# A change to a kernel

A Trainium2 kernel in raw Bass. Each change is traced through the code before it is run; then its result is given, and at the end why.

## The inputs

From the reference program:

~~~python
D_MODEL = 1024
BATCH = 1
SEQ = 256
DEPTH = 2
CTX_LEN = 256
GRID_W = 64
N_HEADS = 8
HEAD_DIM = 64
ATT_W = N_HEADS * HEAD_DIM
WIN_ROWS = 8
WIN_COLS = 16
HY_W = 512
HY_ORDER = 2
HY_SHORT = 3
HY_EMB = 33
HY_BANDS = (HY_EMB - 1) // 2
HY_FILT = 64
HY_DECAY_TARGET = 1e-2
HY_FAST_PCT = 0.3
HY_SLOW_PCT = 1.5
HY_MAX_DECAY = math.log(HY_DECAY_TARGET) / HY_FAST_PCT
HY_MIN_DECAY = math.log(HY_DECAY_TARGET) / HY_SLOW_PCT
HY_DECAY_SHIFT = 0.05
PROJ_W = 3 * ATT_W + 3 * HY_W + 2 * D_MODEL
D_FF = 2816
N_EXPERTS = 8
TOP_K = 2
N_DENSE = (DEPTH + 1) // 2
N_MOE = DEPTH // 2
N_MOD = 6
EPS = 1e-6
kernel_name = "hybrid_na_hyena_moe_dit_block"
_drawn_inputs = setup_inputs
def setup_inputs(seed: int = 0) -> dict:
    key = jax.random.key(seed)
    ks = jax.random.split(key, 32)
    f32 = jnp.float32
    def nrm(k, shape, s):
        return s * jax.random.normal(k, shape, f32)
    D = D_MODEL
    return {
        'x': nrm(ks[0], (BATCH, SEQ, D), 1.0),
        'c': nrm(ks[1], (BATCH, D), 1.0),
        'ctx': nrm(ks[2], (BATCH, CTX_LEN, D), 1.0),
        'c_ctx': nrm(ks[3], (D,), 1.0),
        'w_mod': nrm(ks[4], (DEPTH, D, N_MOD * D), 0.5 * D ** -0.5),
        'b_mod': nrm(ks[5], (DEPTH, N_MOD * D), 0.02),
        'norm1_g': 1.0 + nrm(ks[6], (DEPTH, D), 0.02),
        'norm2_g': 1.0 + nrm(ks[7], (DEPTH, D), 0.02),
        'w_in': nrm(ks[8], (DEPTH, D, PROJ_W), D ** -0.5),
        'rpb': nrm(ks[9], (DEPTH, N_HEADS, 2 * WIN_ROWS - 1, 2 * WIN_COLS - 1), 0.1),
        'hy_conv_w': nrm(ks[10], (DEPTH, HY_SHORT, 3 * HY_W), HY_SHORT ** -0.5),
        'hy_conv_b': nrm(ks[11], (DEPTH, 3 * HY_W), 0.02),
        'hy_w1': nrm(ks[12], (DEPTH, HY_EMB, HY_FILT), HY_EMB ** -0.5),
        'hy_b1': nrm(ks[13], (DEPTH, HY_FILT), 0.1),
        'hy_w2': nrm(ks[14], (DEPTH, HY_FILT, HY_FILT), HY_FILT ** -0.5),
        'hy_b2': nrm(ks[15], (DEPTH, HY_FILT), 0.1),
        'hy_w3': nrm(ks[16], (DEPTH, HY_FILT, HY_ORDER * HY_W), 0.05 * HY_FILT ** -0.5),
        'hy_freq': 1.0 + nrm(ks[17], (DEPTH, 2, HY_FILT), 0.02),
        'hy_bias': nrm(ks[18], (DEPTH, HY_ORDER, HY_W), 0.5),
        'w_pa': nrm(ks[19], (DEPTH, ATT_W, D), ATT_W ** -0.5),
        'w_pb': nrm(ks[20], (DEPTH, HY_W, D), HY_W ** -0.5),
        'w_o': nrm(ks[21], (DEPTH, D, D), D ** -0.5),
        'ffn_w1': nrm(ks[22], (N_DENSE, D, D_FF), D ** -0.5),
        'ffn_w3': nrm(ks[23], (N_DENSE, D, D_FF), D ** -0.5),
        'ffn_w2': nrm(ks[24], (N_DENSE, D_FF, D), D_FF ** -0.5),
        'moe_router': nrm(ks[25], (N_MOE, D, N_EXPERTS), D ** -0.5),
        'moe_w1': nrm(ks[26], (N_MOE, N_EXPERTS, D, D_FF), D ** -0.5),
        'moe_w3': nrm(ks[27], (N_MOE, N_EXPERTS, D, D_FF), D ** -0.5),
        'moe_w2': nrm(ks[28], (N_MOE, N_EXPERTS, D_FF, D), D_FF ** -0.5),
        'final_g': 1.0 + nrm(ks[29], (D,), 0.02),
    }
def setup_inputs(seed=0):
    import zlib
    import numpy as np
    out = dict(_drawn_inputs(seed))
    spreads = {}
    factors = {'norm1_g': 6.966,
     'norm2_g': 15.917,
     'rpb': 48.185,
     'hy_conv_b': 8.0,
     'hy_b1': 3.435,
     'hy_b2': 2.899,
     'hy_freq': 8.0,
     'final_g': 8.87}
    for name, (base, spread) in spreads.items():
        noise = np.random.default_rng([zlib.crc32(name.encode()), seed]).standard_normal(out[name].shape)
        drawn = base * np.exp(spread * noise) if base else spread * noise
        out[name] = __import__('jax').numpy.asarray(drawn.astype(out[name].dtype))
    for name, factor in factors.items():
        out[name] = (out[name] * factor).astype(out[name].dtype)
    return out
~~~

## The kernel

This version passes the check below. Parts that the changes do not touch are left out, as marked.

~~~python
import math
from contextlib import ExitStack
import numpy as np
import concourse.bass as bass
from concourse import mybir
F32 = mybir.dt.float32
R32 = mybir.dt.float32r
U32 = mybir.dt.uint32
ALU = mybir.AluOpType
ACT = mybir.ActivationFunctionType
AX = mybir.AxisListType.X
P = 128
D = 1024
DK = D // P
L = 256
TOK = 2 * L
# ... lines 17 to 19 left out
HEADS, HD = 8, 64
GRID, WIN = 64, 16
# ... lines 22 to 24 left out
NE = 8
BLK = 256
# ... lines 27 to 32 left out
NEG = -1e30
# ... lines 34 to 40 stand in the diff
SMALL_AT = {name: sum(c for _, c in SMALL[:i]) for i, (name, _) in enumerate(SMALL)}
N_SMALL = sum(c for _, c in SMALL)
POS_AT, FW1_AT, FW2_AT, FB_AT, N_MLP = 0, 256, 384, 448, 452
MOD_U, U_U, QKV_U, MERGE_U, WO_U, UP_U, DOWN_U = 24, 6, 6, 16, 4, 22, 16
MRING = 4
MCH = 48
MTRIPS = MOD_U // MRING
MODB, MTB = 4, 5
# ... lines 49 to 51 left out
SHIFT1, SCALE1, GATE1, SHIFT2, SCALE2, GATE2 = range(6)
# ... lines 53 to 57 left out
CAP, GRP = 96, 32
# ... lines 59 to 65 left out
SHORT = (1, 4, 7)
LONG_FROM = len(SHORT)
GATHERS = ((0, 1), (2, 3, 4), (5, 6, 7))
GATHER_STEPS = (4, 8, 8)
# ... lines 70 to 92 left out
def build(nc, t, out):
    base, n_units = unit_bases()
    top = ExitStack()
    with top:
        def sem(name):
            return top.enter_context(nc.semaphore(name))
# ... lines 99 to 107 left out
        X = sb(top, "x_residual", [P, DK, TOK])
# ... lines 109 to 114 left out
        ident = part_of("ident")
# ... lines 116 to 122 left out
        place_key, place_at, short_from = part_of("place_key"), part_of("place_at"), part_of("short_from")
        router = part_of("moe_router", "p (k e) -> p k e", k=DK)
        ones = sb(top, "ones", [P, P])
        eps = sb(top, "eps", [P, 1])
        unused = sb(top, "unused", [P, 1])
        svec = sb(top, "svec", [P, DK, P // MRING])
        mod = sb(top, "modulation", [P, 2 * MCH, 2])
        na1 = sb(top, "norm1_scale", [P, DK, 2])
        na2 = sb(top, "norm2_scale", [P, DK, 2])
        rs = sb(top, "rms", [P, TOK])
        mrow = rs[:, 0:BLK]
        sq = sb(top, "squares", [P, 2, TOK])
        act1 = sb(top, "filter_act", [P, L + 1])
        lone = sb(top, "lone_taps", [P, 8])
        PS = top.enter_context(nc.psum_tensor("psum", [P, 8, 512], F32))
        st = ExitStack()
        raw = sb(st, "raw_units", [P, 2, 2048])
        WH = sb(st, "units_hi", [P, 2, 2048], R32)
        WL = sb(st, "units_lo", [P, 2, 2048], R32)
        m1 = ExitStack()
        mring = sb(m1, "mod_units", [P, MRING, 2048])
# ... lines 144 to 148 left out
        HL = sb(st, "h_lo", [P, DK, TOK], R32)
# ... lines 150 to 167 left out
        def mod_rows(l, i):
            return mrow if l or 2 <= i < LATE_TRIP else mrow0[:]
# ... lines 170 to 193 left out
        bias = place("att_bias", 52, [P, HEADS, 6 * GRID])
        mask = place("att_mask", 64, [P, 6 * GRID])
        S = place("scores", 75, [P, 2, TOK])
# ... lines 197 to 203 left out
        MH = place("merged_hi", 51, [P, DK, TOK], R32)
        ML = place("merged_lo", 67, [P, DK, TOK], R32)
        part = place("hyena_part", 28, [P, DK, TOK])
# ... lines 207 to 214 left out
        def at(name, kb, shape, dt=F32):
            with ExitStack() as here:
                if kb:
                    sb(here, "gap_" + name, [P, int(kb * 256)])
                return sb(here, name, shape, dt)
        ering = [at(f"expert_units{n}", kb, [P, 2048]) for n, kb in enumerate(SLOTS_KB)]
        HTH = at("moe_h_tokens_hi", 32, [P, 2, D], R32)
        HTL = at("moe_h_tokens_lo", 40, [P, 2, D], R32)
        tri = at("before", 124, [P, P])
        iot = at("iota", 124.5, [P, ROUNDS * CAP])
        logits = at("logits", 126.5, [P, 2, NE])
# ... lines 226 to 230 left out
        msk = at("chosen", 127.0625, [P, 2, NE])
        wex = at("expert_weight", 127.125, [P, 2, NE])
        over = at("overflow", 127.1875, [P, NE])
        overi = at("overflow_flag", 127.25, [P, NE], mybir.dt.int32)
        rank = at("rank", 127.3125, [P, 2, NE])
# ... lines 236 to 242 stand in the diff
        gate_rows = at("gate2_rows", 141.5, [P, D])
        final_rows = at("final_rows", 145.5, [P, D])
# ... lines 245 to 253 left out
        key = at("place_keys", 162.0, [P, NE])
        place_of = at("places", 162.03125, [P, NE])
        order_f = at("expert_order_f", 162.0625, [P, NE])
        order_i = at("expert_order", 162.09375, [P, NE], mybir.dt.int32)
        rank_at = at("rank_by_place", 162.125, [P, 2, NE])
        late = at("rank_is_late", 162.1875, [P, 2, NE])
# ... lines 260 to 265 stand in the diff
        consts_in = sem("consts_in")
# ... lines 267 to 273 left out
        unit_done = sem("unit_done")
        evac = sem("evac")
# ... lines 276 to 282 left out
        md_pe = sem("md_pe")
        md_row, md_tr, md_out = sem("md_row"), sem("md_turn"), sem("md_out")
        setup_done = sem("setup_done")
        f_pe, f_po, f_ac, f_dv = (sem("f_" + s) for s in ("pe", "po", "ac", "dv"))
        n_sq, n_pe, n_rt = sem("n_sq"), sem("n_pe"), sem("n_rt")
        n_add = sem("n_add")
        n_t, n_hi, n_lo = sem("n_t"), sem("n_hi"), sem("n_lo")
# ... lines 290 to 302 left out
        o_ready = sem("o_ready")
# ... lines 304 to 309 stand in the diff
        p_sel = sem("p_sel")
        e_in = [sem(f"e_in{n}") for n in range(RING)]
        e_use, e_silu, e_mid, e_t = (sem("e_" + s) for s in ("use", "silu", "mid", "turned"))
        z_d, e_y = sem("z_down"), sem("e_out")
        y_gated, y_high, y_low, sc_pe, sc_ev = (sem("scatter_" + s) for s in ("gated", "hi", "lo", "pe", "ev"))
        x_pe, x_act, x_dve, gate_ready = (sem("x_" + s) for s in ("turned", "act", "dve", "gate_diag"))
        p_tr, p_selT = sem("p_tr"), sem("p_selT")
        rows_sent, row_ready, final_in = (sem("row_" + s) for s in ("sent", "index", "final"))
        row_in = [[sem(f"row_in{c_}{j_}") for j_ in range(2)] for c_ in range(2)]
        t_sq, t_sum, t_bias, t_root = (sem("t_" + s) for s in ("sq", "sum", "bias", "root"))
        g_pe, g_act, g_dve = (sem("g_" + s) for s in ("pe", "act", "dve"))
# ... lines 321 to 330 left out
        evb, n = [{}, {}], 0
# ... lines 332 to 337 left out
        att_steps = [[(qc, h) for qc in range(2 * l, 4) for h in range(HEADS)] for l in range(2)]
# ... lines 339 to 345 stand in the diff
            return sq[:, it % 2, 0:L] if q else scaled[:, k, s * L:(s + 1) * L]
# ... lines 347 to 366 left out
        def gather_steps_before(g, i):
            return sum(GATHER_STEPS) * g + sum(GATHER_STEPS[:i])
        def gather_out(i, j):
# ... lines 370 to 381 stand in the diff
            return PS[:, 0, :].rearrange("p (j t) -> p j t", j=2) if l else PS[:, 0:2, :]
# ... lines 383 to 397 left out
            def load(u, s, dst, src):
                sp.dma_start(dst, src).then_inc(raw_in[s], 16)
# ... lines 400 to 507 left out
        def _(pool):
            def load(dst, src, s):
                pool.dma_start(dst, src).then_inc(s, 16)
# ... lines 511 to 528 left out
            for l in range(2):
# ... lines 530 to 548 left out
                for k in range(1, pooled[2 * l + 1]):
                    square_add(2 * l + 1, k)
# ... lines 551 to 558 stand in the diff
                    pool.indirect_dma_start(to[:, c, :], None, expert_rows,
                                            bass.IndirectOffsetOnAxis(ap=row_i[:, 2 * c + j:2 * c + j + 1], axis=0)).then_inc(row_in[c][j], 16)
        @block.scalar
        def _(act):
            A = nc.scalar.activation
# ... lines 564 to 579 left out
            def norm_square(q, k):
                c0 = norm_c0[q]
                if 2 <= k < pooled[q] + 2:
                    act.wait_ge(n_add, adds_before[q] + max(1, k - 2))
                elif 8 * q + k >= 2:
                    act.wait_ge(n_pe, 8 * q + k - 1)
                slot = k % 2
                A(sq[:, slot, c0:TOK], X[:, k, c0:TOK], ACT.Square).then_inc(n_sq, 1)
            def root_table():
                A(unused[:], eps[:, 0:1], ACT.Sqrt)
            def norm_root(q):
                c0 = norm_c0[q]
                act.wait_ge(n_pe, 8 * q + 8)
                A(rs[:, c0:TOK], PS[:, 7, c0:TOK], ACT.Sqrt, bias=eps[:, 0:1], scale=1.0 / D).then_inc(n_rt, 1)
            def norm_hi(q, shift, hh, first=0, count=2 * DK):
                mb = MCH * (q // 2) + shift * DK
                todo = norm_items(q)
                for j in range(first, min(first + count, len(todo))):
                    k, s = todo[j]
                    it = items_before[q] + j
                    act.wait_ge(n_t, it + 1)
                    if q == 0:
                        act.wait_ge(md_out, 2)
                    dst = hh[:, k, 0:L] if q == 3 else hh[:, k, s * L:(s + 1) * L]
                    A(dst, norm_in(q, k, s, it), ACT.Identity,
                      bias=mod[:, mb + k, s:s + 1]).then_inc(n_hi, 1)
# ... lines 606 to 616 left out
            for l in range(2):
# ... lines 618 to 744 left out
                for i in range(4):
# ... lines 746 to 758 left out
                    A(MH[:, 2 * i:2 * i + 2, c0:TOK], sg[:, :, c0:TOK], ACT.Identity, scale=0.5).then_inc(m_hi, 1)
                act.wait_ge(n_lo, items_before[2 * l + 1])
                root_table()
# ... lines 762 to 772 stand in the diff
                    A(srows[:], srows[:], ACT.Silu).then_inc(rows_ready, 1)
# ... lines 774 to 783 left out
                    for m in range(DK):
                        for n in range(2):
                            u = b["down"] + 2 * m + n + 2
                            hi(u, n, u // 2, 11 * P if m < DK - 1 else 2048)
# ... lines 788 to 808 stand in the diff
                    if n:
                        act.wait_ge(e_mid, n)
                    A(sil[:, 0:rounds(g, e), 0:FF_W[r]], up_out(0, FF_W[r])[:, 0:rounds(g, e)], ACT.Silu).then_inc(e_silu, 1)
# ... lines 812 to 815 left out
                def high(e):
                    s, n = scatters_before(g, e), slots(g, e)
                    for i, (a, b) in enumerate(PIECES):
                        act.wait_ge(y_gated, 3 * s + i + 1)
# ... lines 820 to 830 stand in the diff
                        act.wait_ge(p_tr, 4 * g - 3 + q + 1 if g else 1)
                        if g:
                            A(selTs[0:CAP, 2 * q:2 * q + 2, :], PS[0:CAP, 6 + q % 2, :].rearrange("p (e t) -> p e t", e=2), ACT.Copy).then_inc(p_selT, 1)
                        else:
                            A(selT[0:CAP, 0, :], PS[0:CAP, 7, 0:L], ACT.Copy).then_inc(p_selT, 1)
                gathered(0)
# ... lines 837 to 850 stand in the diff
# ... lines 851 to 876 left out
        def _(dve):
# ... lines 878 to 907 left out
            def mod_row(l, i):
                dve.wait_ge(md_pe, MRING * trip(l, i) + MRING)
                V_.tensor_copy(mod_rows(l, i), mod_rows_out(l, i)).then_inc(md_row, 1)
            def mod_out(l, i):
                dve.wait_ge(md_tr, trip(l, i) + 1)
                m = bass.ds(MCH * l + 2 * MRING * CHUNK_AT[i], 2 * MRING)
                turned = mod_turn_out(l, i).rearrange("p (j n x) -> p n j x", j=2, n=MRING)[:, :, :, 0:2]
                TT(mod[:, m, :].rearrange("p (n j) s -> p n j s", j=2), turned,
                   bmod[:, m].rearrange("p (n j) -> p n j", j=2).unsqueeze(3).to_broadcast([P, MRING, 2, 2]),
                   ALU.add).then_inc(md_out, 1)
# ... lines 918 to 937 left out
            def norm_reciprocal(q):
                c0 = norm_c0[q]
                dve.wait_ge(n_rt, q + 1)
                link(V_.reciprocal(rs[:, c0:TOK], rs[:, c0:TOK]))
# ... lines 942 to 977 left out
            for l in range(2):
# ... lines 979 to 1166 left out
                for i in range(4):
# ... lines 1168 to 1177 left out
                    TT(sg[:, :, c0:TOK], sg[:, :, c0:TOK], part[:, 2 * i:2 * i + 2, c0:TOK], ALU.add).then_inc(m_sum, 1)
                    merge_lo(8 + 2 * i + 3)
                    dve.wait_ge(m_hi, 4 * l + i + 1)
# ... lines 1181 to 1186 stand in the diff
                            m = 2 * n + j
                            cols = slice(s * L, (s + 1) * L)
                            last = STT(X[:, m, cols], PS[:, 2 * (n % 2) + j, cols], mod[:, MCH * l + GATE1 * DK + m, s:s + 1],
                                       X[:, m, cols], ALU.mult, ALU.add)
# ... lines 1191 to 1198 stand in the diff
                    mod_row(0, LATE_TRIP)
# ... lines 1200 to 1211 left out
                    for m in range(DK):
# ... lines 1213 to 1225 left out
                        if m == DK - 2:
# ... lines 1227 to 1244 stand in the diff
            for c in range(2):
                last = V_.max_index(ti[:, c, :], tv[:, c, :], logits[:, c, :])
# ... lines 1247 to 1252 left out
            TT(gt[:, :, 0:1], tv[:, :, 1:2], tv[:, :, 0:1], ALU.subtract).then_inc(r_top, 1)
            dve.wait_ge(r_mask, 1)
            link(TS(rank[:], msk[:], -1000.0, 1000.0, ALU.mult, ALU.add))
# ... lines 1256 to 1268 stand in the diff
            by_place(rank_at[:], rank[:])
            link(TT(late[:], rank_at[:], short_from.unsqueeze(1).to_broadcast([P, 2, NE]), ALU.is_ge))
# ... lines 1271 to 1301 left out
            def row_bias_of(n):
# ... lines 1303 to 1311 stand in the diff
            def experts(g):
# ... lines 1313 to 1319 stand in the diff
                    dve.wait_ge(e_use, done_at(g, e, "up3", r))
# ... lines 1321 to 1396 left out
                def added(e, h):
                    s = scatters_before(g, e)
                    for c in range(2):
# ... lines 1400 to 1402 left out
                        STT(XT[:, c, h * 512:(h + 1) * 512], PS[:, 2 * h + c, :], wex[:, c, e:e + 1], XT[:, c, h * 512:(h + 1) * 512],
                            ALU.mult, ALU.add).then_inc(sc_ev, 1)
                def rows_added():
                    for j, rows in enumerate((first_row, second_row)):
# ... lines 1407 to 1417 stand in the diff
                    dve.wait_ge(p_tr, 4 * g - 3)
                for i in range(NE // 2):
                    pair = [P, 2, 2, CAP]
                    TT(sel[:, :, 2 * i:2 * i + 2, :], iot[:, g * CAP:(g + 1) * CAP].unsqueeze(1).unsqueeze(1).to_broadcast(pair),
                       each_expert(rank_at[:, :, 2 * i:2 * i + 2], pair), ALU.is_equal).then_inc(p_sel, 1)
                    if i == 0:
                        if g == 0:
                            tokens_lo(1)
# ... lines 1426 to 1431 stand in the diff
                for e in range(NE):
                    if e:
                        turned(e - 1, 2)
# ... lines 1435 to 1444 stand in the diff
                    turned(e, 1)
# ... lines 1446 to 1467 left out
        def _(pe):
            MM, TR = nc.tensor.matmul, nc.tensor.transpose
            def mm3(o, wh, wl, xh, xl, first, last):
                MM(o, wh, xh, start=first, stop=False)
                MM(o, wh, xl, start=False, stop=False)
                return MM(o, wl, xh, start=False, stop=last)
            def ready(u):
                pe.wait_ge(lo_done, u + 1)
            def cols(s, k, j):
                a = k * BLK + j * P
                return slice(a, a + P)
            def features(s, banks, c0, xh, xl, ks=range(DK), wk=None):
                for j in range(2):
                    for n, k in enumerate(ks):
                        w = n if wk is None else wk + n
                        last = mm3(PS[:, banks + j, c0:TOK], WH[:, s, cols(s, w, j)], WL[:, s, cols(s, w, j)],
                                   xh[:, k, c0:TOK], xl[:, k, c0:TOK], n == 0, n == len(ks) - 1)
                return last
            def norm_sums(q, ks=range(DK)):
                c0 = norm_c0[q]
                for k in ks:
                    if k < pooled[q] - 1:
                        continue
                    if k == pooled[q] - 1:
                        pe.wait_ge(n_add, adds_before[q] + pooled[q] - 1)
                        MM(PS[:, 7, c0:TOK], ones[:], square_sum(q), start=True, stop=False).then_inc(n_pe, pooled[q])
# ... lines 1494 to 1504 stand in the diff
                        pe.wait_ge(m0_in[u], 16 * i)
                    else:
                        pe.wait_ge(m_in[u], 16)
                    for k in range(2 * u, 2 * u + 2):
                        for n in range(MRING):
                            a = k % 2 * D + n * BLK
                            last = MM(mod_rows_out(l, i)[n * rows:(n + 1) * rows], svec[:, k, :],
                                      mslot(l, i, u)[:, a:a + BLK], start=k == 0, stop=k == DK - 1)
                    last.then_inc(md_pe, 1)
            def mod_turn(l, i):
                pe.wait_ge(md_row, trip(l, i) + 1)
                if l or i:
                    pe.wait_ge(md_out, trip(l, i))
                for j in range(2):
                    last = TR(mod_turn_out(l, i)[:, j * P:(j + 1) * P], mod_rows(l, i)[:, j * P:(j + 1) * P], ident)
                last.then_inc(md_tr, 1)
# ... lines 1521 to 1604 left out
            for l in range(2):
# ... lines 1606 to 1783 left out
                for i in range(4):
# ... lines 1785 to 1800 left out
                        pe.wait_ge(g_part, 4 * l + 4)
# ... lines 1802 to 1807 stand in the diff
                    if n == 0:
                        for k in range(DK):
                            if k % 2 == 0:
                                pe.wait_ge(m_lo, 4 * l + 1 + k // 2)
                            for j in range(2):
# ... lines 1813 to 1823 stand in the diff
                    pe.wait_ge(evac, evb[0]["wo"] + WO_U)
                    streamed(1, 0).then_inc(unit_done, 1)
# ... lines 1826 to 1837 left out
                    for m in range(DK):
                        pe.wait_ge(evac, evb[l]["down"] + m - 1)
                        for s in range(2):
# ... lines 1841 to 1848 left out
                            last.then_inc(unit_done, 1)
                            if s == 0 and m:
                                norm_sums(2, [m - 1])
# ... lines 1852 to 1875 stand in the diff
                def gather(i):
                    first, n = GATHERS[i][0], len(GATHERS[i])
                    kp, before = DK // GATHER_STEPS[i], gather_steps_before(g, i)
                    for j in range(GATHER_STEPS[i]):
# ... lines 1880 to 1885 stand in the diff
                            pe.wait_ge((g_act, g_dve)[j], before // 2)
# ... lines 1887 to 1899 left out
                def up(e, kind, r):
# ... lines 1901 to 1908 left out
                    for u in range(4):
                        arrived(n + u)
                        W = ering[(n + u) % RING][:, 0:8 * w].rearrange("p (k c f) -> p k c f", k=2, c=4)
# ... lines 1912 to 1919 left out
                def down(e, r):
# ... lines 1921 to 1925 left out
                    for u in range(units_of("down", r)):
# ... lines 1927 to 1929 left out
                        W = ering[(n + u) % RING][:].rearrange("p (k c f) -> p k c f", k=2, c=4)
# ... lines 1931 to 1938 left out
                def last_down():
                    e, E = NE - 1, NE * g + NE - 1
                    n = unit_at(g, e, "down", 2)
                    for rr in range(rounds(g, e)):
                        for u in range(3):
# ... lines 1944 to 1947 left out
                            W = ering[(n + u) % RING][:].rearrange("p (k c f) -> p k c f", k=2, c=4)
# ... lines 1949 to 1958 left out
                def scatter(e):
# ... lines 1960 to 1963 left out
                    for h in range(2):
# ... lines 1965 to 1968 left out
                        for i, Y, ready in ((0, YH, y_high), (1, YL, y_low)):
                            pe.wait_ge(ready, 3 * s + (1, 3)[h])
                            for c in range(2):
                                ins = MM(PS[:, 2 * h + c, :], sel_turned(g, e)[0:rows, c * P:(c + 1) * P], Y[0:rows, h * 512:(h + 1) * 512],
# ... lines 1973 to 1990 stand in the diff
                        if g == 0:
                            pe.wait_ge(p_sel, NE // 2)
                            pe.wait_ge(x_dve, 3)
                            for c in range(2):
                                ins = TR(PS[0:CAP, 7, c * P:(c + 1) * P], sel[:, c, NE - 1, :].bitcast(F32), ident)
                        else:
                            pe.wait_ge(p_sel, NE // 2 * g + q + 1)
                            if q < 2:
                                pe.wait_ge((g_act, g_dve)[q], gather_steps_before(g, 1) // 2)
                            else:
                                pe.wait_ge(p_selT, 4 * g - 3 + q - 1)
                            for j in range(2):
                                for c in range(2):
# ... lines 2004 to 2026 stand in the diff
# ... lines 2027 to 2040 left out
        self.eng, self.sem, self.n, self.i, self.per = eng, sem, 0, None, 0
# ... lines 2042 to 2046 left out
    def link(self, ins):
        ins.then_inc(self.sem, 1)
        self.n += 1
        self.eng.wait_ge(self.sem, self.n if self.i is None else self.n + self.per * self.i)
# ... lines 2051 to 2098 left out
        row, key = np.divmod(np.arange(6 * GRID), GRID)
# ... lines 2100 to 2153 left out
~~~

## The check

Each version is built for the chip and then run in the instruction-level simulator with its race detector on. The run must end, and the outputs must be finite and agree with the reference within bounds. A version can fail by a data race, a semaphore race, a deadlock, NaN or inf, wrong values, a read of memory that it has not written, or a refusal by the build. The simulator fills memory that was never written with NaN and refuses most reads of bytes that still belong to an earlier tile. The race detector takes semaphore waits and drains, with what follows from them, as order. Queue order serves between TensorE's matmuls and transposes, except in the row-tile case below; on another engine it does not order a compute instruction's write after an earlier compute instruction's read, whatever the distance. It also counts as data races, when nothing orders them, two engines on one PSUM bank and 32-partition quadrant, reads included; two matmuls from different row tiles of one tiling mode into one bank and quadrant; and two Pool instructions in which different Q7 cores both read or both write the same 16 partitions, the cores being counted from each operand's start partition. A wait on an engine's compute instruction covers its earlier compute instructions. Most reads of SBUF or PSUM bytes last written under another tensor's name are refused, padding included.

## Change 1, to the kernel above

~~~diff
--- before.py
+++ after.py
@@ -34,7 +34,7 @@
 MAGIC = 1.5 * 2.0 ** 23
 TWO_PI_PARTS = (6.28125, 0.0019350051879882812, 3.0199157663446036e-07)
 PI_CLIP = 3.1415925
-HTB = (1, 2, 3, 0)
+XTB = (4, 5, 0, 1)
 SMALL = (("cc", 2 * DK), ("ident", P), ("b_mod", 96), ("norm1_g", 2 * DK), ("norm2_g", 2 * DK),
          ("hy_conv_w", 72), ("hy_conv_b", 24), ("lone_decay", 8), ("row_base", NE), ("row_limit", NE),
          ("place_key", NE), ("place_at", NE), ("short_from", NE), ("moe_router", DK * 8))
@@ -236,7 +236,6 @@
         expert_rows = nc.dram_tensor("expert_rows", (rows_before(NE - 1), D), F32, kind="Internal").ap()
         mid = at("expert_mid", 127.5, [P, ROUNDS, BLK])
         midT = at("expert_midT", 130.5, [P, 8, CAP])
-        mo_h = at("moe_h", 133.5, [P, DK, L])
         selT = at("scatter", 30, [P, 1, L], R32)
         XT = at("x_tokens", 133.5, [P, 2, D])
         YO = at("expert_out", 104, [P, D])
@@ -260,6 +259,14 @@
         below = at("keys_below", 127.5, [P, NE, NE])
         at_place = at("expert_at_place", 127.75, [P, NE, NE])
         spread = at("by_place", 128.0, [P, 2, NE, NE])
+        router_n = at("router_scaled", 128.5, [P, DK, NE])
+        router_s = at("router_shifted", 128.75, [P, DK, NE])
+        tok_sums = at("token_square_parts", 129.0, [P, 2, 3])
+        tok_sum = at("token_square_sums", 129.0625, [P, 2])
+        tok_root = at("token_roots", 129.125, [P, 2])
+        tok_scale = at("token_scales", 129.1875, [P, 2])
+        logit_shift = at("logit_shift", 129.25, [P, NE])
+        shift_sum = at("router_shift_sum", 129.3125, [P, NE])
         sil = at("expert_silu", 149.5, [P, ROUNDS, BLK])
         G = at("gathered", 152.5, [P, DK, 3, CAP])
         sel = at("select", 24, [P, 2, NE, CAP], R32)
@@ -304,6 +311,8 @@
         r_pe, r_mask, r_rank, r_ev, h_tr, h_ev, h_lo = (sem("r_" + s) for s in
             ("pe", "mask", "rank", "ev", "htr", "hev", "hlo"))
         r_top = sem("r_top")
+        router_ready, shift_ready, tok_sq, tok_sum_ready, tok_root_ready, tok_ready = (sem("r_" + s) for s in
+            ("scaled", "shift", "sq", "sum", "root", "scale"))
         flag_ready = sem("flag_ready")
         order_ready = sem("order_ready")
         r_cnt = sem("r_cnt")
@@ -339,7 +348,7 @@
         def spectrum_bank(l, q):
             return (q + 2) % 8 if l else (0, 1, 2, 3, 6, 7)[q % 6]
         norm_c0 = [0, 0, 0, L, L, L]
-        pooled = [0, 6, 6, 6, 0, 0]
+        pooled = [0, 6, 6, 0, 0, 0]
         adds_before = [sum(c - 1 for c in pooled[:q] if c) for q in range(6)]
         items_before = [0, 16, 32, 48, 56]
         def norm_in(q, k, s, it):
@@ -370,12 +379,18 @@
             n, kp = len(GATHERS[i]), DK // GATHER_STEPS[i]
             return G[:, kp * j:kp * (j + 1), 0:n, :], \
                 PS[:, 6 + j % 2, 0:kp * n * CAP].rearrange("p (k e s) -> p k e s", k=kp, e=n)
+        def gather_evictions(i, j):
+            kp = DK // GATHER_STEPS[i]
+            to, of = gather_out(i, j)
+            for kk in range(kp):
+                k = kp * j + kk
+                yield to[:, kk], of[:, kk], na2[:, k, 1:2], mod[:, MCH + SHIFT2 * DK + k, 1:2]
         def trip(l, i):
             return MTRIPS if l else i
         def mod_rows_out(l, i):
-            return PS[:, 6 if (l, i) == (1, MTRIPS - 1) else MODB, 0:BLK]
+            return PS[:, 7 if (l, i) == (1, MTRIPS - 1) else MODB, 0:BLK]
         def mod_turn_out(l, i):
-            return PS[:, 6, BLK:2 * BLK] if (l, i) == (1, MTRIPS - 1) else PS[:, MTB, 0:BLK]
+            return PS[:, 3, 0:BLK] if (l, i) == (1, MTRIPS - 1) else PS[:, MTB, 0:BLK]
         def up_out(bank, w):
             return PS[:, bank:bank + 2, :].rearrange("p b (r f) -> p (b r) f", f=BLK)[:, 0:ROUNDS, 0:w]
         def att_gates(l):
@@ -551,8 +566,9 @@
             pool.wait_ge(unit_done, base[1]["wo"])
             load(tri[:], t["tri"], bias_in)
             load(iot[:], t["iota"], bias_in)
+            pool.wait_ge(g_pe, GATHER_STEPS[0])
+            load(final_rows[:], t["final_rows"], final_in)
             pool.wait_ge(row_ready, 1)
-            load(final_rows[:], t["final_rows"], final_in)
             pool.wait_ge(rows_sent, 16 * (NE - 1))
             for j, to in enumerate((first_row, second_row)):
                 for c in range(2):
@@ -762,11 +778,12 @@
                 for n in range(WO_U):
                     if l == 0 or n < 2:
                         hi(b["wo"] + n + 2, n % 2, b["wo"] // 2 + (n + 2) // 2)
-                    act.wait_ge(evac, evb[l]["wo"] + n + 1)
-                    for k in range(2 * n, 2 * n + 2):
-                        norm_square(2 * l + 1, k)
-                norm_root(2 * l + 1)
+                    if l == 0:
+                        act.wait_ge(evac, evb[l]["wo"] + n + 1)
+                        for k in range(2 * n, 2 * n + 2):
+                            norm_square(2 * l + 1, k)
                 if l == 0:
+                    norm_root(1)
                     norm_hi(1, SHIFT2, HH)
                     act.nop().then_inc(up_silu, 1)
                     act.wait_ge(rows_in, 16)
@@ -788,21 +805,34 @@
                         act.wait_ge(evac, evb[0]["down"] + m + 1)
                         norm_square(2, m)
                 else:
-                    act.wait_ge(unit_done, n_units)
-                    norm_hi(3, SHIFT2, mo_h)
+                    for part, pair, c, a, b_, to in ((0, 1, 0, 0, 512, 0), (0, 1, 1, 0, 512, 512), (1, 2, 0, 0, 256, 0), (1, 2, 1, 0, 256, 256), (2, 3, 0, 256, 512, 512), (2, 3, 1, 256, 512, 768)):
+                        act.wait_ge(h_tr, 2 * pair + c + 1)
+                        if part:
+                            act.wait_ge(tok_sq, part)
+                        A(sq[:, to // TOK, to % TOK:to % TOK + b_ - a], PS[:, XTB[2 * (pair // 2) + c], a:b_], ACT.Square,
+                          accum_out=tok_sums[:, c, part:part + 1]).then_inc(tok_sq, 1)
+                    act.wait_ge(tok_sum_ready, 1)
+                    A(tok_root[:], tok_sum[:], ACT.Sqrt, bias=eps[:, 0:1], scale=1.0 / D).then_inc(tok_root_ready, 1)
             def tokens_hi(hf):
                 for c in range(2):
-                    act.wait_ge(h_tr, 2 * hf + c + 1)
-                    A(HTH[:, c, hf * 512:(hf + 1) * 512], PS[:, HTB[2 * hf + c], :], ACT.Copy).then_inc(h_ev, 1)
+                    A(HTH[:, c, hf * 512:(hf + 1) * 512], PS[:, XTB[2 * hf + c], :], ACT.Identity,
+                      scale=tok_scale[:, c:c + 1]).then_inc(h_ev, 1)
+            act.wait_ge(tok_ready, 1)
             for hf in range(2):
                 tokens_hi(hf)
+            for c in range(2):
+                A(XT[:, c, 512:D], PS[:, XTB[2 + c], :], ACT.Copy).then_inc(x_act, 1)
+            act.wait_ge(md_pe, MRING * MTRIPS + MRING)
+            A(mod_rows(1, MTRIPS - 1), mod_rows_out(1, MTRIPS - 1), ACT.Copy).then_inc(md_row, 1)
             act.wait_ge(r_top, 1)
             A(gt[:, :, 1:2], gt[:, :, 0:1], ACT.Exp).then_inc(r_ev, 1)
             def experts(g):
                 def gathered(i):
                     for j in range(0, GATHER_STEPS[i], 2):
                         act.wait_ge(g_pe, gather_steps_before(g, i) + j + 1)
-                        A(*gather_out(i, j), ACT.Copy).then_inc(g_act, 1)
+                        for to, of, scale, shift in gather_evictions(i, j):
+                            last = A(to, of, ACT.Identity, bias=shift, scale=scale)
+                        last.then_inc(g_act, 1)
                 def silu(e, r):
                     n = ROUNDS * (NE * g + e) + r
                     act.wait_ge(e_use, done_at(g, e, "up1", r))
@@ -820,11 +850,8 @@
                         if s and i == 0:
                             act.wait_ge(sc_pe, 4 * s)
                         A(YH[0:n, a:b], YO[0:n, a:b], ACT.Copy).then_inc(y_high, 1)
-                def tokens_turned():
-                    for c in range(2):
-                        act.wait_ge(x_pe, 2 * c + 1)
-                        A(XT[:, c, 0:4 * P], PS[:, 6, :], ACT.Copy).then_inc(x_act, 1)
-                    act.wait_ge(x_pe, 5)
+                def gates_spread():
+                    act.wait_ge(x_pe, 1)
                     A(gate_rows[:, 0:4 * P], PS[:, 6, :], ACT.Copy).then_inc(x_act, 1)
                 def select_turned():
                     for q in range(4 if g else 1):
@@ -837,14 +864,17 @@
                 for e in range(NE):
                     silu(e, 0)
                     if e == 0:
-                        if g == 0:
-                            tokens_turned()
-                        select_turned()
+                        if g:
+                            select_turned()
                     elif g:
                         high(e - 1)
                     else:
+                        if e == 1:
+                            gates_spread()
                         rows_out(e - 1)
                     silu(e, 1)
+                    if g == 0 and e == 1:
+                        select_turned()
                     silu(e, 2)
                     if e + 1 in GATHER_AT:
                         gathered(GATHER_AT[e + 1])
@@ -1181,6 +1211,9 @@
                     STT(ML[:, 2 * i:2 * i + 2, c0:TOK], sg[:, :, c0:TOK], 0.5, MH[:, 2 * i:2 * i + 2, c0:TOK].bitcast(F32),
                         ALU.mult, ALU.subtract).then_inc(m_lo, 1)
                 for n in range(WO_U):
+                    if l and n == 2:
+                        dve.wait_ge(shift_ready, 1)
+                        V_.tensor_copy(logit_shift[:], PS[:, 7, 0:NE])
                     dve.wait_ge(unit_done, b["wo"] + n + 1)
                     for j in range(2):
                         for s in range(l, 2):
@@ -1191,8 +1224,13 @@
                     last.then_inc(evac, 1)
                     if l == 0 or n < 2:
                         lo(b["wo"] + n + 2, n % 2)
-                norm_reciprocal(2 * l + 1)
+                    if l and n == 0:
+                        shift2 = mod[:, MCH + SHIFT2 * DK:MCH + (SHIFT2 + 1) * DK, 1]
+                        TT(router_n[:], router, na2[:, :, 1].unsqueeze(2).to_broadcast([P, DK, NE]), ALU.mult).then_inc(router_ready, 1)
+                        link(TT(router_s[:], router, shift2.unsqueeze(2).to_broadcast([P, DK, NE]), ALU.mult))
+                        V_.tensor_reduce(shift_sum[:], router_s[:].rearrange("p k e -> p e k"), AX, ALU.add).then_inc(router_ready, 1)
                 if l == 0:
+                    norm_reciprocal(1)
                     norm_lo(1, SHIFT2, na2, HH, HL)
                     for credit in (up_mid, up_lo):
                         dve.nop().then_inc(credit, 1)
@@ -1227,18 +1265,25 @@
                             rows_biased(SHIFT1, GATE1, 0, BOTH_ROWS)
                     dve.wait_ge(md_rows, 2)
                 else:
-                    norm_lo(3, SHIFT2, na2, None, None)
-                    mod_row(1, MTRIPS - 1)
+                    dve.wait_ge(tok_sq, 6)
+                    V_.tensor_reduce(tok_sum[:], tok_sums[:], AX, ALU.add).then_inc(tok_sum_ready, 1)
+                    dve.wait_ge(tok_root_ready, 1)
+                    V_.reciprocal(tok_scale[:], tok_root[:]).then_inc(tok_ready, 1)
+                    dve.wait_ge(tok_ready, 1)
             def tokens_lo(hf):
                 for c in range(2):
                     dve.wait_ge(h_ev, 2 * hf + c + 1)
-                    TT(HTL[:, c, hf * 512:(hf + 1) * 512], PS[:, HTB[2 * hf + c], :],
-                       HTH[:, c, hf * 512:(hf + 1) * 512].bitcast(F32), ALU.subtract).then_inc(h_lo, 1)
+                    if hf:
+                        dve.wait_ge(x_act, c + 1)
+                    STT(HTL[:, c, hf * 512:(hf + 1) * 512], PS[:, XTB[2 * hf + c], :], tok_scale[:, c:c + 1],
+                        HTH[:, c, hf * 512:(hf + 1) * 512].bitcast(F32), ALU.mult, ALU.subtract).then_inc(h_lo, 1)
             def each_expert(ap, shape):
                 return ap.unsqueeze(3).to_broadcast(shape)
             dve.wait_ge(bias_in, 16 * 6)
             dve.wait_ge(r_pe, 1)
-            link(V_.tensor_copy(logits[:], PS[:, 4:6, 0:NE]))
+            for c in range(2):
+                last = STT(logits[:, c, :], PS[:, 6, c * NE:(c + 1) * NE], tok_scale[:, c:c + 1], logit_shift[:], ALU.mult, ALU.add)
+            link(last)
             for c in range(2):
                 last = V_.max(tv[:, c, :], logits[:, c, :])
             link(last)
@@ -1256,13 +1301,12 @@
             square, twice = [P, NE, NE], [P, 2, NE, NE]
             tokens_lo(0)
             dve.wait_ge(r_cnt, 1)
-            link(STT(key[:], PS[:, 4, 0:NE], float(NE), place_key, ALU.mult, ALU.add))
+            link(STT(key[:], PS[:, 2, 0:NE], float(NE), place_key, ALU.mult, ALU.add))
             link(TT(below[:], key[:].unsqueeze(1).to_broadcast(square), key[:].unsqueeze(2).to_broadcast(square), ALU.is_lt))
             link(V_.tensor_reduce(place_of[:], below[:], AX, ALU.add))
             link(TT(at_place[:], place_of[:].unsqueeze(1).to_broadcast(square), place_at.unsqueeze(2).to_broadcast(square), ALU.is_equal))
-            mod_out(1, MTRIPS - 1)
             dve.wait_ge(r_rank, 1)
-            link(TT(rank[:], rank[:], PS[:, 5, 0:2 * NE].rearrange("p (c e) -> p c e", c=2), ALU.add))
+            link(TT(rank[:], rank[:], PS[:, 3, 0:2 * NE].rearrange("p (c e) -> p c e", c=2), ALU.add))
             def by_place(dst, src):
                 link(TT(spread[:], src.unsqueeze(2).to_broadcast(twice), at_place[:].unsqueeze(1).to_broadcast(twice), ALU.mult))
                 link(V_.tensor_reduce(dst, spread[:], AX, ALU.add))
@@ -1303,9 +1347,9 @@
                 dve.wait_ge(t_sq, n)
                 TS(row_bias[:], row_sum[:, 0, :], 1.0 / D, EPS, ALU.mult, ALU.add).then_inc(t_bias, 1)
             def overflow():
-                dve.wait_ge(r_cnt, 1)
-                link(TS(over[:], place_of[:], LONG_FROM - 0.5, float(GRP), ALU.is_lt, ALU.mult))
-                link(TT(over[:], over[:], PS[:, 4, 0:NE], ALU.add))
+                link(TS(order_f[:], place_of[:], LONG_FROM - 0.5, float(GRP), ALU.is_lt, ALU.mult))
+                link(TT(over[:], key[:], place_key, ALU.subtract))
+                link(STT(over[:], over[:], 1.0 / NE, order_f[:], ALU.mult, ALU.add))
                 link(V_.tensor_reduce(over[:, 0:1], over[:], AX, ALU.max))
                 TS(overi[:, 0:1], over[:, 0:1], CAP + 0.5, None, ALU.is_gt).then_inc(flag_ready, 1)
                 dve.wait_ge(flag_ready, 1)
@@ -1313,7 +1357,9 @@
                 def gathered(i):
                     for j in range(1, GATHER_STEPS[i], 2):
                         dve.wait_ge(g_pe, gather_steps_before(g, i) + j + 1)
-                        V_.tensor_copy(*gather_out(i, j)).then_inc(g_dve, 1)
+                        for to, of, scale, shift in gather_evictions(i, j):
+                            last = TS(to, of, scale, shift, ALU.mult, ALU.add)
+                        last.then_inc(g_dve, 1)
                 def product(e, r):
                     n = ROUNDS * (NE * g + e) + r
                     dve.wait_ge(e_silu, n + 1)
@@ -1407,11 +1453,11 @@
                         for c in range(2):
                             dve.wait_ge(row_in[c][j], 16)
                             link(STT(XT[:, c, :], rows[:, c, :], row_w[:, c, j:j + 1], XT[:, c, :], ALU.mult, ALU.add))
-                def tokens_turned():
+                def first_halves():
                     for c in range(2):
-                        dve.wait_ge(x_pe, 2 * c + 2)
-                        V_.tensor_copy(XT[:, c, 4 * P:D], PS[:, 7, :]).then_inc(x_dve, 1)
-                    dve.wait_ge(x_pe, 6)
+                        V_.tensor_copy(XT[:, c, 0:4 * P], PS[:, XTB[c], :]).then_inc(x_dve, 1)
+                def gates_spread():
+                    dve.wait_ge(x_pe, 2)
                     V_.tensor_copy(gate_rows[:, 4 * P:D], PS[:, 7, :]).then_inc(x_dve, 1)
                 if g:
                     dve.wait_ge(e_use, N_EXPERT_UNITS * g)
@@ -1426,6 +1472,7 @@
                             expert_order()
                         gathered(0)
                         if g == 0:
+                            mod_out(1, MTRIPS - 1)
                             gate_weights()
                             overflow()
                             gate_spread()
@@ -1435,10 +1482,12 @@
                     product(e, 0)
                     if e == 0:
                         if g == 0:
-                            tokens_turned()
+                            first_halves()
                     elif g:
                         parted(e - 1)
                     else:
+                        if e == 1:
+                            gates_spread()
                         gated(e - 1)
                     turned(e, 0)
                     product(e, 1)
@@ -1494,11 +1543,11 @@
                         continue
                     pe.wait_ge(n_sq, 8 * q + k + 1)
                     MM(PS[:, 7, c0:TOK], ones[:], sq[:, k % 2, c0:TOK], start=k == 0, stop=k == DK - 1).then_inc(n_pe, 1)
-            def mod_units(l, i):
+            def mod_units(l, i, first=0, end=MRING):
                 if l or i:
                     pe.wait_ge(md_row, trip(l, i))
                 rows = P // MRING
-                for u in range(MRING):
+                for u in range(first, end):
                     if l:
                         pe.wait_ge(m2_in[u], 16)
                     elif i:
@@ -1802,6 +1851,20 @@
                     if i >= 2:
                         pe.wait_ge(m_sum, 4 * l + i - 1)
                     features(1, bank + 2, c0, OAH, OAL, range(4)).then_inc(unit_done, 1)
+                def tokens_turn(pair):
+                    pe.wait_ge(evac, evb[1]["wo"] + pair + 1)
+                    if pair == WO_U - 1:
+                        pe.wait_ge(tok_sq, 4)
+                    for c in range(2):
+                        for m in (2 * pair, 2 * pair + 1):
+                            last = TR(PS[:, XTB[2 * (m // 4) + c], m % 4 * P:(m % 4 + 1) * P], X[:, m, L + c * P:L + (c + 1) * P], ident)
+                        last.then_inc(h_tr, 1)
+                    for m in (2 * pair, 2 * pair + 1):
+                        for c in range(2):
+                            last = MM(PS[:, 6, c * NE:(c + 1) * NE], X[:, m, L + c * P:L + (c + 1) * P], router_n[:, m, :],
+                                      start=m == 0 and c == 0, stop=m == DK - 1, skip_group_check=True)
+                    if pair == WO_U - 1:
+                        last.then_inc(r_pe, 1)
                 for n in range(WO_U):
                     ready(b["wo"] + n)
                     pe.wait_ge(evac, evb[l]["wo"] + n - 1)
@@ -1813,11 +1876,23 @@
                                 last = mm3(PS[:, j, c0:TOK], WH[:, 0, cols(0, k, j)], WL[:, 0, cols(0, k, j)],
                                            MH[:, k, c0:TOK], ML[:, k, c0:TOK], k == 0, k == DK - 1)
                     else:
-                        last = features(n % 2, 2 * (n % 2), c0, MH, ML)
+                        for j in range(2):
+                            if l and j:
+                                if n == 1:
+                                    pe.wait_ge(router_ready, 2)
+                                    MM(PS[:, 7, 0:NE], ones[:], shift_sum[:], start=True, stop=True).then_inc(shift_ready, 1)
+                                tokens_turn(n - 1)
+                            for k in range(DK):
+                                last = mm3(PS[:, 2 * (n % 2) + j, c0:TOK], WH[:, n % 2, cols(n % 2, k, j)], WL[:, n % 2, cols(n % 2, k, j)],
+                                           MH[:, k, c0:TOK], ML[:, k, c0:TOK], k == 0, k == DK - 1)
                     last.then_inc(unit_done, 1)
-                    if n:
-                        norm_sums(2 * l + 1, (2 * n - 2, 2 * n - 1))
-                norm_sums(2 * l + 1, (DK - 2, DK - 1))
+                    if n and l == 0:
+                        norm_sums(1, (2 * n - 2, 2 * n - 1))
+                if l:
+                    mod_units(1, MTRIPS - 1, 0, 1)
+                    tokens_turn(WO_U - 1)
+                else:
+                    norm_sums(1, (DK - 2, DK - 1))
                 if l == 0:
                     mod_units(0, LATE_TRIP)
                     ready(b["up"])
@@ -1852,24 +1927,13 @@
                         if m == DK - 2:
                             pe.wait_ge(md_use, BOTH_ROWS)
                             filter_taps(1)
-            mod_units(1, MTRIPS - 1)
-            pe.wait_ge(n_rt, 4)
-            for k in range(DK):
-                pe.wait_ge(n_hi, items_before[3] + k + 1)
-                for c in range(2):
-                    last = MM(PS[:, 4 + c, 0:NE], mo_h[:, k, c * P:(c + 1) * P], router[:, k, :], start=k == 0, stop=k == DK - 1)
-                if k == DK - 1:
-                    last.then_inc(r_pe, 1)
-                for c in range(2):
-                    turned = TR(PS[:, HTB[2 * (k // 4) + c], k % 4 * P:(k % 4 + 1) * P], mo_h[:, k, c * P:(c + 1) * P], ident)
-                    if k % 4 == 3:
-                        turned.then_inc(h_tr, 1)
-            mod_turn(1, MTRIPS - 1)
+            mod_units(1, MTRIPS - 1, 1, 3)
             pe.wait_ge(r_mask, 1)
-            MM(PS[:, 4, 0:NE], ones[:], msk[:, 0, :], start=True, stop=False)
-            MM(PS[:, 4, 0:NE], ones[:], msk[:, 1, :], start=False, stop=True).then_inc(r_cnt, 1)
-            MM(PS[:, 5, 0:2 * NE], tri[:], msk[:].rearrange("p c e -> p (c e)"), start=True, stop=True)
-            MM(PS[:, 5, NE:2 * NE], ones[:], msk[:, 0, :], start=False, stop=True, skip_group_check=True).then_inc(r_rank, 1)
+            MM(PS[:, 2, 0:NE], ones[:], msk[:, 0, :], start=True, stop=False)
+            MM(PS[:, 2, 0:NE], ones[:], msk[:, 1, :], start=False, stop=True).then_inc(r_cnt, 1)
+            MM(PS[:, 3, 0:2 * NE], tri[:], msk[:].rearrange("p c e -> p (c e)"), start=True, stop=True)
+            MM(PS[:, 3, NE:2 * NE], ones[:], msk[:, 0, :], start=False, stop=True, skip_group_check=True).then_inc(r_rank, 1)
+            mod_units(1, MTRIPS - 1, 3, 4)
             pe.wait_ge(h_ev, 2)
             pe.wait_ge(h_lo, 2)
             def experts(g):
@@ -1880,6 +1944,8 @@
                         if i == 0 and g == 0 and j == 2:
                             pe.wait_ge(h_ev, 4)
                             pe.wait_ge(h_lo, 4)
+                        if g == 0 and i == 0 and j == 1:
+                            pe.wait_ge(md_row, MTRIPS + 1)
                         if j >= 2:
                             pe.wait_ge((g_act, g_dve)[j % 2], (before + j) // 2)
                         elif before:
@@ -1973,18 +2039,11 @@
                                          start=i == 0, stop=i == 1)
                                 if i:
                                     ins.then_inc(sc_pe, 1)
-                def tokens_turn():
-                    for q in range(4):
-                        pe.wait_ge((g_act, g_dve)[q % 2], gather_steps_before(g, 1) // 2)
-                        if q >= 2:
-                            pe.wait_ge((x_act, x_dve)[q % 2], q // 2)
-                        for kk in range(4):
-                            c = L + q // 2 * P
-                            ins = TR(PS[:, 6 + q % 2, kk * P:(kk + 1) * P], X[:, q % 2 * 4 + kk, c:c + P], ident)
-                        ins.then_inc(x_pe, 1)
+                def gates_spread():
+                    pe.wait_ge(g_act, gather_steps_before(g, 1) // 2)
+                    pe.wait_ge(g_dve, gather_steps_before(g, 1) // 2)
                     pe.wait_ge(gate_ready, 1)
                     for h in range(2):
-                        pe.wait_ge((x_act, x_dve)[h], 2)
                         MM(PS[:, 6 + h, :], ones[:], gate_diag[:, 4 * h:4 * h + 4, :].rearrange("p k f -> p (k f)"), start=True, stop=True).then_inc(x_pe, 1)
                 def select_turn():
                     for q in range(4 if g else 1):
@@ -2004,23 +2063,28 @@
                                     ins = TR(PS[0:CAP, 6 + q % 2, j * L + c * P:j * L + (c + 1) * P], sel[:, c, 2 * q + j, :].bitcast(F32), ident)
                         ins.then_inc(p_tr, 1)
                 pe.wait_ge(p_sel, NE // 2 * g + 1)
+                gather(0)
                 if g == 0:
-                    pe.wait_ge(md_out, MTRIPS + 1)
-                gather(0)
+                    mod_turn(1, MTRIPS - 1)
+                    pe.wait_ge(x_act, 2)
                 for e in range(NE):
                     up(e, "up1", 0)
+                    if g == 0 and e == 0:
+                        pe.wait_ge(md_out, MTRIPS + 1)
                     up(e, "up3", 0)
+                    if g == 0 and e == 1:
+                        gates_spread()
                     if e:
                         down(e - 1, 2)
                         if g:
                             scatter(e - 1)
                             pe.wait_ge(sc_ev, 4 * scatters_before(g, e))
-                    else:
-                        if g == 0:
-                            tokens_turn()
+                    elif g:
                         select_turn()
                     up(e, "up1", 1)
                     up(e, "up3", 1)
+                    if g == 0 and e == 1:
+                        select_turn()
                     down(e, 0)
                     up(e, "up1", 2)
                     up(e, "up3", 2)
~~~

### Trace

1. Hunks in order.
- `HTB` becomes `XTB = (4, 5, 0, 1)`.
- `mo_h` goes; eight small tiles come at 128.5 to 129.34 KiB.
- Six new semaphores.
- `pooled[3]` goes from 6 to 0.
- `gather_evictions` is new; the last modulation trip uses bank 7 for rows, bank 3 for the turn.
- Pool: `final_rows` loads after `g_pe >= 4`.
- ACT: norm 3 goes; six Squares from PSUM with `accum_out`, a Sqrt, scaled `tokens_hi`, `XT` upper halves from banks 0 and 1, the `mod_rows` copy, scaled gathers; `gates_spread` and, for g = 0, `select_turned` move to e = 1.
- DVE: `logit_shift` from bank 7, `router_n`, `router_s`, `shift_sum`, token scales, logits from bank 6, `key` from bank 2, `rank` from bank 3, later `mod_out`, `overflow` from `key`, `first_halves`.
- PE: `mod_units` in ranges, `tokens_turn(pair)` among the wo units, counts into banks 2 and 3, `mod_turn` after `gather(0)`.

2. Do the turns overwrite live wo banks? Wo unit n writes banks `2*(n%2)+j`. Pairs 0 and 1 (m 0 to 3) write banks 4 and 5; pairs 2 and 3 write banks 0 and 1. Pair 2 waits `evac >= wo + 3`, the eviction of unit 2 from banks 0 and 1. That bank reuse is ordered.

3. Do ACT's Squares collide with PE? Part 0 waits `h_tr` 3 and 4, after pair 1 completes banks 4 and 5. Part 1 waits 5 and 6 and reads banks 0 and 1, columns 0:256. Pair 3 writes those banks only after `pe.wait_ge(tok_sq, 4)`. Part 2 waits 7 and 8. No cycle: `h_tr` 6 comes before PE's wait on `tok_sq`.

4. Does `sq` get rewritten without order? Written regions: part 0 slot 0 (Square 1) and slot 1 (Square 2); part 1 slot 0 halves, after `tok_sq >= 1`; part 2 slot 1 halves, after `tok_sq >= 2`. Each rewrite waits on its earlier writer. `tok_sum` waits `tok_sq` 6, and all six columns of `tok_sums` are written by then.

5. Router accumulation in bank 6: two groups, columns 0:8 and 8:16, `start` only for m = 0, c = 0. The Trainium skill, "PSUM — Partial Sum Buffer", states this works for disjoint columns: the second group finds its bits cleared and overwrites. `mod_units` now starts its group in bank 7, not 6. The shift matmul also uses bank 7.

6. Bank 7 reuse. DVE copies `logit_shift` before the unit-2 evictions. PE's `tokens_turn(2)` waits `evac >= wo + 3`, a later DVE instruction, and precedes `mod_units(1, 5, 0, 1)`. The copy has no increment of its own, but a wait on a later instruction covers it; its read in the logits STT follows `dve.wait_ge(tok_ready, 1)`, which covers it too. ACT copies the rows after `md_pe >= 28`; gather step j = 1 writes bank 7 after `md_row >= 7` (MTRIPS = 24/4 = 6, so `MTRIPS + 1` = 7; the trip index above is 5, `trip` gives 6). Ordered.

7. Banks 2 and 3. The count matmuls wait `r_mask`, from DVE after the unit-3 evictions. `mod_turn` writes bank 3 after `p_sel >= 1`, which follows DVE's `rank` read of bank 3. `mod_out` waits `md_tr`; `up3` waits `md_out` 7. The bank used by `up3` is in lines left out. `overflow` recovers the count as (`key` − `place_key`)/8, which matches the `key` formula.

8. Banks 4 and 5 between ACT and DVE. ACT reads bank 4 (`h_ev` 1), bank 5 (`h_ev` 2), then banks 0 and 1 only. DVE's `tokens_lo(0)` waits `h_ev` 1 and 2. For banks 0 and 1, ACT reads them again for `XT`; DVE's `tokens_lo(1)` waits `x_act >= c + 1`. Bank 0 on DVE after `x_act` 1 overlaps only ACT's bank 1. No collision. `up1` for e = 0 follows `x_act >= 2` and `h_lo >= 4`.

9. `first_halves` reads banks 4 and 5 late, after `product(0, 0)`, with no wait. Does PE write banks 4 or 5 before or beside it? In PE order for e = 0 come `up1`, `up3`, `up1`, `up3`, `down(0, 0)`. `up_out(0, ...)` is banks 0 and 1. The banks of `down` are in lines left out. `down(0, 0)` needs `turned(0, 0)`, which DVE issues after `first_halves`, so a down write is covered. The mid transposes follow `e_mid` from `product`, which is before `first_halves`, and write `midT`, not a PSUM bank.

10. `XT` at 133.5 KiB no longer shares a live `mo_h`; ACT writes it after `tok_ready`, following all wo work. `gate_diag` placement is left out. New tiles at 128.5 KiB clear `spread` (128.0 + 0.5 KiB) and lie inside `mid` (127.5 to 130.5). `mid` is first written in `product`, after their last reads on DVE; those are covered by `link` waits. ACT's last `tok_scale` read is covered by `h_ev` 4. `router_n` is written at n = 0 of wo; whether 128.5 KiB still holds live wo operands depends on placements left out.

11. Counters. `x_pe`: now 1 and 2, matching the waits. `x_act`: 2 from `XT`, 3 from gates. `x_dve`: 2 from `first_halves`, 3 from gates, so `select_turn`'s `x_dve >= 3` still guards bank 7. `router_ready` reaches 2 from two in-order DVE instructions. `n_sq`, `n_pe`, `n_rt`, `n_hi` lose norm 3; `items_before` is unchanged and no printed wait needs q = 3 counts.

12. `gates_spread` on PE now runs at e = 1. Between `gather(0)` and it lies `gather(GATHER_AT[...])`? GATHERS starts are 0, 2, 5, so gather 1 comes near e = 1's end, after the gates; the waits on `g_act`, `g_dve` 2 cover gather 0. Does gather 1, j = 1, write bank 7 while ACT copies `selT`? For j < 2 the printed lines show a wait on `g_act`/`g_dve` 2. ACT runs `select_turned` before `silu(1, 2)`; PE's later down work depends on it through `e_silu`, `e_mid`. The place of the gather call is left out. Bank 6 gate copy precedes `silu(1, 1)` likewise.

13. Gather scaling: `na2[:, k, 1:2]` and SHIFT2 of layer 1 must exist before the last trip's `mod_out`; the removed `norm_lo(3)` ran before that trip as well. Where `na2` for layer 1 is formed is left out; if inside `norm_lo`, it would be stale, but `na2` is passed in as an argument. Each DVE op takes one PSUM tensor input. Empty slots now hold the shift rather than zero; they are not selected on scatter. Gather j = 0 writes bank 6 after `p_sel`, past the logits read.

14. No printed line shows a fault. The riskiest access is `first_halves` on banks 4 and 5, closed for down writes by `turned(e, 0)` following it; next comes `mod_units` on bank 7, closed by `pe.wait_ge(evac, ...)`. The forecast is a pass, with a race in unprinted banks as the main risk.

Verdict before the run: it passes the check (chance of passing: 60 in 100).

### Result

The version passed the check. It also gave the right result on a Trainium2 chip.

## Why change 1 passed

A near version failed with a data race:

~~~text
PsumBankConflict: PSUM bank conflict (core 0): DVE READ(psum) and the earlier PE WRITE(psum) both use PSUM bank 3, partitions 0-31, and nothing orders them: the earlier instruction is PE instruction #5128 and engine DVE is only synchronized with PE instructions through #5123.
Prior Instruction I-13179 :  PE Matmult out=[dt.float32@psum_set+1536:[[4096, 32], [1, 256]]] in=[dt.float32@expert_units7_set+1024:[[2048, 128], [1, 256]], dt.float32@svec_set+32:[[256, 128], [1, 32]]] start_tensor_calc=False stop_tensor_calc=False tile_size=(128, 32) tile_position=(0, 0) 
[cut]
~~~

From that version to this one (the hunks that bear on the fault; 6 others are left out):

~~~diff
--- before.py
+++ after.py
@@ -389,7 +389,7 @@
             return MTRIPS if l else i
         def mod_rows_out(l, i):
-            return PS[:, 3 if (l, i) == (1, MTRIPS - 1) else MODB, 0:BLK]
+            return PS[:, 7 if (l, i) == (1, MTRIPS - 1) else MODB, 0:BLK]
         def mod_turn_out(l, i):
-            return PS[:, 3, BLK:2 * BLK] if (l, i) == (1, MTRIPS - 1) else PS[:, MTB, 0:BLK]
+            return PS[:, 3, 0:BLK] if (l, i) == (1, MTRIPS - 1) else PS[:, MTB, 0:BLK]
         def up_out(bank, w):
             return PS[:, bank:bank + 2, :].rearrange("p b (r f) -> p (b r) f", f=BLK)[:, 0:ROUNDS, 0:w]
@@ -1212,4 +1212,7 @@
                         ALU.mult, ALU.subtract).then_inc(m_lo, 1)
                 for n in range(WO_U):
+                    if l and n == 2:
+                        dve.wait_ge(shift_ready, 1)
+                        V_.tensor_copy(logit_shift[:], PS[:, 7, 0:NE])
                     dve.wait_ge(unit_done, b["wo"] + n + 1)
                     for j in range(2):
@@ -1227,7 +1230,4 @@
                         link(TT(router_s[:], router, shift2.unsqueeze(2).to_broadcast([P, DK, NE]), ALU.mult))
                         V_.tensor_reduce(shift_sum[:], router_s[:].rearrange("p k e -> p e k"), AX, ALU.add).then_inc(router_ready, 1)
-                    if l and n == 2:
-                        dve.wait_ge(shift_ready, 1)
-                        V_.tensor_copy(logit_shift[:], PS[:, 7, 0:NE])
                 if l == 0:
                     norm_reciprocal(1)
~~~

Layer 1's first `mod_units(1, MTRIPS - 1, 0, 1)` is issued right after wo unit 3, with no `evac` wait between. Unit 3 fills banks `2 * (n % 2) + j` = 2 and 3, which DVE then evicts.

The near version put `mod_rows_out` in bank 3. The message names offset 1536 = 3 × 512, `svec_set+32` and `+1024`: k = 1, n = 0, partitions 0-31. DVE is ordered only through #5123, likely the last wo matmul; four k = 0 matmuls then lead to #5128. The DVE reader is cut from the message; it is likely the eviction `STT(X[:, m, cols], PS[:, 2 * (n % 2) + j, cols], ...)`, columns 256:512 against 0:256.

The rule, in the message and in the Trainium skill, "PSUM — Partial Sum Buffer": two engines on one bank and quadrant need ordering, even at disjoint columns. That version on a chip: not run.

`PS[:, 7 if (l, i) == (1, MTRIPS - 1) else MODB, 0:BLK]` removes the pair. Bank 7's last reader, the `logit_shift` copy, now stands before unit 2's evictions, so `pe.wait_ge(evac, evb[1]["wo"] + pair + 1)` for pair 2 covers it before `mod_units` writes. In the near version that copy followed the `evac` increment.

The trace in hindsight. The forecast was right. Step 6 decided it: it tied the `logit_shift` copy to `evac >= wo + 3` ahead of `mod_units` on bank 7; its counts 28 and 7 recount correctly. Step 2 did not note that banks 2 and 3 are still being evicted when `mod_units` starts. Steps 7, 9, 10, 12 and 13 rested on left-out lines: the source of `r_mask`, the banks of `up3` and `down`, the placements at 128.5 KiB, the gather call, `na2`. The pass settles these for the check: the race detector for the banks and placements, `first_halves` on banks 4 and 5 included, and the comparison of values for `na2`.

To carry over. When a matmul group is moved up among another phase's matmuls or given a new PSUM bank, list the banks still awaiting eviction at that point, and check that a wait already passed by PE covers the chosen bank's last reader. Disjoint columns of one bank and quadrant do not keep two engines apart.
